# A change to a kernel

A Trainium2 kernel in raw Bass. Each change is traced through the code before it is run; then its result is given, and at the end why.

## The inputs

From the reference program:

~~~python
D_MODEL = 1024
BATCH = 1
SEQ = 256
DEPTH = 2
N_MIXERS = 2
Q_BLOCK = 128
ROPE_THETA = 10000.0
NORM_EPS = 1e-6
DIFF_HEAD_DIM = 64
DIFF_HEADS = D_MODEL // (2 * DIFF_HEAD_DIM)
DIFF_QK_WIDTH = DIFF_HEADS * 2 * DIFF_HEAD_DIM
DIFF_V_DIM = 2 * DIFF_HEAD_DIM
DIFF_V_WIDTH = DIFF_HEADS * DIFF_V_DIM
MLA_NOPE = 128
MLA_ROPE = 64
MLA_QK_DIM = MLA_NOPE + MLA_ROPE
MLA_V = 128
MLA_HEADS = D_MODEL // MLA_V
MLA_Q_LORA = 3 * D_MODEL // 8
MLA_KV_LORA = D_MODEL // 4
MLA_A_WIDTH = MLA_Q_LORA + MLA_KV_LORA + MLA_ROPE
N_GROUPS = 8
EXPERTS_PER_GROUP = 8
N_EXPERTS = N_GROUPS * EXPERTS_PER_GROUP
TOP_K = 2
EXPERT_FF = D_MODEL // 4
DEPTH_2 = 1
HEAD_DIM = 64
N_HEADS_SWA = D_MODEL // (2 * HEAD_DIM)
N_KV_SWA = max(1, N_HEADS_SWA // 4)
N_HEADS_FOX = D_MODEL // (2 * HEAD_DIM)
WINDOW = 128
BLOCK = 128
D_FF = ((8 * D_MODEL // 3 + 127) // 128) * 128
CONV_WIDTH = 3
EPS = 1e-6
NEG = -1e30
Q_A = N_HEADS_SWA * HEAD_DIM
KV_A = N_KV_SWA * HEAD_DIM
F_B = N_HEADS_FOX
def setup_inputs(seed=0):
    out = dict(first_inputs(seed))
    for name, value in second_inputs(seed + 1).items():
        if name != "x":
            out[name + "_2"] = value
    return out
def setup_inputs(seed=0):
    import zlib
    import numpy as np
    out = dict(_drawn_inputs(seed))
    spreads = {}
    factors = {'diff_lambda_k2': 4.106,
     'mla_q_a_norm': 5.603,
     'mla_kv_a_norm': 2.992,
     'mla_q_norm': 7.694,
     'mla_k_norm': 5.313,
     'moe_b_group': 3.882,
     'moe_b_expert': 3.93,
     'b_ada_2': 3.371,
     'g_attn_2': 7.717,
     'b_f_2': 3.42,
     'sinks_2': 170.309,
     'g_mlp_2': 4.803,
     'conv_b_2': 8.0}
    for name, (base, spread) in spreads.items():
        noise = np.random.default_rng([zlib.crc32(name.encode()), seed]).standard_normal(out[name].shape)
        drawn = base * np.exp(spread * noise) if base else spread * noise
        out[name] = __import__('jax').numpy.asarray(drawn.astype(out[name].dtype))
    for name, factor in factors.items():
        out[name] = (out[name] * factor).astype(out[name].dtype)
    return out
~~~

## The kernel

This version passes the check below. Parts that the changes do not touch are left out, as marked.

~~~python
import math
from contextlib import ExitStack
import numpy as np
import concourse.bass as bass
from concourse import mybir
ALU = mybir.AluOpType
ACT = mybir.ActivationFunctionType
F32 = mybir.dt.float32
I32 = mybir.dt.int32
AX = mybir.AxisListType.X
P = 128
S = 256
TT = S // P
D = 1024
DC = D // P
# ... lines 16 to 18 left out
NB = 512
# ... lines 20 to 32 left out
HEADS = 8
ROT = 64
MLA_Q, MLA_KV, MLA_QK, NOPE = 384, 256, 192, 128
# ... lines 36 to 39 left out
SPAN = 3 * P
# ... lines 41 to 71 left out
    before = (np.arange(P)[:, None] < np.arange(P)[None, :]).astype(np.float32)
# ... lines 73 to 77 left out
def build(nc, t, out):
    with ExitStack() as ctx:
# ... lines 80 to 86 left out
        def sem(name):
            return Signal(ctx.enter_context(nc.semaphore(name)))
        counted_up = {}
        def shared(kind, total):
            if kind not in counted_up:
                counted_up[kind] = [ctx.enter_context(nc.semaphore(kind)), 0]
            signal = Signal(*counted_up[kind])
            counted_up[kind][1] += total
            return signal
        X = sb("X", [P, TT, D])
        hn = sb("hn", [P, TT, D])
        hT = sb("hT", [P, DC, S])
        ring = sb("ring", [P, RING, UNIT])
        A = sb("A", [P, 8192])
        BC = sb("BC", [P, 10240])
        konst = sb("konst", [P, sum(KEPT.values())])
        pT = sb("pT", [P, 2 * SPAN])
        stat = sb("stat", [P, 512])
# ... lines 105 to 109 left out
        ident, ones, before = at["ident"], at["ones"], at["before"]
# ... lines 111 to 115 left out
        gains = sb("gains", [P, 2, 2, DC])
# ... lines 117 to 139 left out
        bank = [ctx.enter_context(nc.psum_tensor(f"bank{i}", [P, NB], F32)) for i in range(8)]
# ... lines 141 to 143 left out
        unit_done = sem("unit_done")
        dve_step, pool_step = sem("dve_step"), sem("pool_step")
# ... lines 146 to 169 left out
        def slot(u):
            s = units[u][2]
            return ring[:, s, :] if s < RING else BC[:, (s - RING) * UNIT:(s - RING + 1) * UNIT]
        def load_unit(sp, u):
            view, src, s, nth, earlier = units[u]
            if earlier is not None:
                sp.wait_ge(*unit_done(earlier + 1))
            sp.dma_start(view(slot(u)), src).then_inc(unit_full[s].sem, 16)
        def unit_here(pe, u):
            pe.wait_ge(*unit_full[units[u][2]](16 * units[u][3]))
        class Stage:
            tensor = vector = scalar = gpsimd = sync = staticmethod(lambda eng: None)
        def norm_stage(tile_ready, gain, shift=None, extra=(), late_root=False):
# ... lines 183 to 197 left out
            def scale(dve, tt):
# ... lines 199 to 212 left out
            def evac(eng, tt, scalar):
# ... lines 214 to 216 left out
                for k in range(4):
                    c = k + 4 * scalar
                    dst, ps = hT[:, c, tt * P:(tt + 1) * P], bank[4 + 2 * tt + scalar][:, k * P:(k + 1) * P]
# ... lines 220 to 235 left out
        def turned_tile(norm):
            def ready(pe, tt):
                if tt == 1:
                    norm.turn(pe, 1)
                norm.tile(pe, tt)
            return ready
        def close_tensor(pe, products, norm):
# ... lines 243 to 250 stand in the diff
            norm.evac(dve, 0, 0)
            products.add(dve, 1, 1)
            norm.scale(dve, 1)
            norm.evac(dve, 1, 0)
        def close_scalar(act, norm):
# ... lines 256 to 263 stand in the diff
            products.add(dve, 1, 1)
            norm.evac(dve, 1, 0)
        def close_tensor_short(pe, products, norm):
# ... lines 267 to 270 left out
        class OutStage:
# ... lines 272 to 284 left out
            def evac_heads(self, eng, tt, g):
                eng.wait_ge(*self.turned(2 * tt + g + 1))
                dst = hT[:, 4 * g:4 * g + 4, tt * P:(tt + 1) * P]
                ps = self.turn_bank(tt, g)[:, :].rearrange("p (c s) -> p c s", c=4)
# ... lines 289 to 297 left out
            def heads_in(self, pe, tt, c):
                pe.wait_ge(*(self.out_v if c >= 4 else self.out_a)(tt + 1))
            def pieces(self, pe, first, last):
# ... lines 301 to 306 stand in the diff
                                         stop=(c == DC - 1))
                    if c == DC - 1:
                        i.then_inc(self.summed.sem, 1)
            def product(self, pe, n):
                for u, view, cn, _ in self.blocks[n][1]:
# ... lines 312 to 317 left out
                    i.then_inc(unit_done.sem, 1)
            def add(self, dve, tt, n):
                if tt == 0:
                    dve.wait_ge(*self.summed(n + 1))
                else:
                    dve.wait_ge(*unit_done(self.blocks[n][1][-1][0] + 1))
                self.add_to(tt, n, bank[2 * (1 - tt) + n][:, :]).then_inc(self.added.sem, 1)
            def ready(self, eng, tt):
                eng.wait_ge(*self.added(2 * (tt + 1)))
            def tensor(self, pe, i, heads_ready):
                if self.heads_norm:
                    if i == HEADS - 1:
# ... lines 330 to 336 stand in the diff
                        self.turn_heads(pe, 0, 1, heads_ready)
                    counts = (0, 2, 2, 2, 2, 2, 2, 2)
                if i >= HEADS:
                    self.pieces(pe, sum(counts[:i - HEADS]), sum(counts[:i - HEADS + 1]))
                if i == 2 * HEADS - 1:
                    self.turn_heads(pe, 1, 0, heads_ready)
                    self.left = sum(counts)
# ... lines 344 to 346 left out
            def scalar(self, act, i):
                if i == (HEADS - 1 if self.heads_norm else HEADS):
                    self.evac_heads(act, 0, 0)
                if i == 2 * HEADS - 1:
                    self.evac_heads(act, 1, 0)
            def vector(self, dve, i):
                if self.heads_norm:
                    if i in (HEADS - 2, 2 * HEADS - 2):
                        self.heads_norm(dve, i // HEADS, 0)
                    if i == HEADS + 1:
# ... lines 357 to 362 stand in the diff
                self.evac_heads(dve, 1, 1)
        def project_stage(name, ready, lhs, blocks, evac, fold=None, sbanks=(0, 1, 2, 3)):
            st = Stage()
            copied = shared("product_copied", TT * len(blocks))
            def ps(n, tt):
# ... lines 368 to 370 left out
            def tensor(pe):
                for n, (w, parts) in enumerate(blocks):
                    if n >= 2:
                        pe.wait_ge(*copied(2 * (n - 1)))
                    total = sum(p[2] for p in parts)
                    for tiles in ([(0,), (1,)] if n == 0 else [(0, 1)]):
                        if n == 0:
                            ready(pe, tiles[0])
                        seen = 0
                        for u, view, cn, keep in parts:
                            unit_here(pe, u)
                            for tt in tiles:
                                for c in range(cn):
                                    i = nc.tensor.matmul(ps(n, tt)[:, 0:w], lhs(seen + c, tt), view(slot(u))[:, c, :],
                                                         start=(seen + c == 0), stop=(seen + c == total - 1))
                            seen += cn
                            if tiles[-1] == 1:
                                i.then_inc((unit_done if not keep else kept[0]).sem, 1)
# ... lines 389 to 395 left out
            def block_ready(eng, n):
                if n in kept_of:
                    eng.wait_ge(*kept[0](kept_of[n]))
                else:
                    eng.wait_ge(*unit_done(last_unit(n) + 1))
            def drain(eng):
                for n, (w, parts) in enumerate(blocks):
                    block_ready(eng, n)
                    for tt in range(TT):
                        evac(eng, n, tt, ps(n, tt)[:, 0:w]).then_inc(copied.sem, 1)
                    if fold:
                        fold(eng, n)
            st.tensor, st.drain, st.copied = tensor, drain, copied
# ... lines 409 to 423 left out
        def turn_stage(name, ready, jobs, scalar_only=False, fill_ready=None, bank0=4):
# ... lines 425 to 431 left out
            def tensor(pe):
                ready(pe)
                for f, fill in enumerate(fills):
                    if f >= 2:
                        left(pe, f - 2)
                    if fill_ready:
                        fill_ready(pe, f)
                    for k, (src, w, dst, scale) in enumerate(fill):
                        for tt in range(TT):
                            i = nc.tensor.transpose(bank[bank0 + f % 2][0:w, k * S + tt * P:k * S + (tt + 1) * P],
                                                    src(tt), ident)
                    i.then_inc(turned.sem, 1)
            def evac(eng, scalar):
                for f, fill in enumerate(fills):
# ... lines 446 to 448 left out
                    for k, (src, w, dst, scale) in enumerate(fill):
                        ps = bank[bank0 + f % 2][0:w, k * S:(k + 1) * S]
# ... lines 451 to 459 left out
            def vector(dve):
                evac(dve, False)
            def scalar(act):
                evac(act, True)
            def done(eng):
                eng.wait_ge(*out_v(by_scalar.count(False)))
                eng.wait_ge(*out_a(by_scalar.count(True)))
            st.tensor, st.vector, st.scalar, st.ready = tensor, vector, scalar, done
# ... lines 468 to 474 stand in the diff
            outs = 1 if mix else maps
            scored, masked, maxed = (shared("head_scored", maps * items), shared("head_masked", maps * items),
                                     shared("head_maxed", TT * sink))
            exped, mixed, turned = (shared("head_exped", items), shared("head_mixed", items if mix else 0),
                                    shared("head_turned", items))
            copied, summed, stored = (shared("head_copied", items), shared("head_summed", items),
# ... lines 481 to 489 left out
            def tensor(pe):
                ready(pe)
                def score(i):
# ... lines 493 to 498 stand in the diff
                            x = nc.tensor.matmul(scores(i, m)[:, 0:w], q(tt), k(0, w), start=(j == 0),
                                                 stop=(j == len(pairs) - 1))
                        x.then_inc(scored.sem, 1)
                def turn(i):
                    tt, h, w = place(i)
                    pe.wait_ge(*(mixed if mix else exped)(i + 1))
                    if i >= 1:
                        pe.wait_ge(*copied(i))
# ... lines 507 to 511 left out
                def sum_v(i):
                    tt, h, w = place(i)
                    pe.wait_ge(*copied(i + 1))
# ... lines 515 to 521 left out
                                                 start=(j == 0), stop=(j == tt))
                    x.then_inc(summed.sem, 1)
                for i in range(ahead):
# ... lines 525 to 538 stand in the diff
            def heads_out(eng, tt, g):
                if heads_ready:
                    heads_ready(eng, tt, g)
                else:
                    eng.wait_ge(*stored(HEADS * tt + 4 * g + 4))
            def vector(dve):
# ... lines 545 to 589 left out
                for i in range(items):
                    if i >= 1:
                        store(i - 1)
                    if i + 2 < items:
# ... lines 594 to 599 stand in the diff
            def scalar(act):
                def exps(i):
                    tt, h, w = place(i)
                    if h < sink:
                        act.wait_ge(*maxed(sink * tt + h + 1))
                    for m in range(maps):
                        if h >= sink:
                            act.wait_ge(*masked(maps * i + m + 1))
                        x = nc.scalar.activation(SC[:, i % 3, m, 0:w], SC[:, i % 3, m, 0:w], ACT.Exp, scale=-1.0,
                                                 bias=nmax[:, i % 3, m:m + 1], accum_out=den[:, i % 3, m:m + 1])
                    if h < sink:
                        x = nc.scalar.activation(dsink[:, i % 3, :], dsink[:, i % 3, :], ACT.Exp)
                    x.then_inc(exped.sem, 1)
                def copy(i):
                    tt, h, w = place(i)
                    act.wait_ge(*turned(i + 1))
                    if i >= 3:
                        act.wait_ge(*summed(i - 2))
                    nc.scalar.activation(turned_p[:, i % 3, 0:outs * w], turn_bank[:, 0:outs * w],
                                         ACT.Copy).then_inc(copied.sem, 1)
                exps(0)
                exps(1)
                for i in range(items):
                    copy(i)
                    if i + 2 < items:
# ... lines 625 to 630 stand in the diff
                    out.scalar(act, i)
                if squares:
                    act.wait_ge(*stored(items))
                    squares(act, items - 1)
# ... lines 635 to 639 left out
        def start_sync(sp):
            def ld(dst, src, signal=loaded):
                sp.dma_start(dst, src).then_inc(signal.sem, 16)
# ... lines 643 to 655 stand in the diff
            for k, name in enumerate(("q1", "k1", "q2", "k2")):
                ld(BC[:, k * ROT:(k + 1) * ROT], t["diff_lambda_" + name][0].partition_broadcast(P))
            ld(ccol, t["c_2"].rearrange("a (p c) -> p (a c)", c=DC))
            ld(subln, t["diff_subln"].rearrange("a p -> p a"))
# ... lines 660 to 666 left out
            for layer in range(2):
                ld(router_b[:, layer, 0:GROUPS], t["moe_b_group"][layer].partition_broadcast(P))
                ld(router_b[:, layer, GROUPS:], t["moe_b_expert"][layer].partition_broadcast(P))
            ld(gains2[:, 0, :], t["g_attn_2"].rearrange("(p c) -> p c", c=DC))
# ... lines 671 to 680 stand in the diff
        lam_exp = sem("lam_exp")
# ... lines 682 to 688 stand in the diff
            have_small(dve)
            l = BC[:, 0:4 * ROT].rearrange("p (k d) -> p k d", k=4)
            pr = BC[:, 4 * ROT:6 * ROT].rearrange("p (k d) -> p k d", k=2)
# ... lines 692 to 713 left out
        def setup_scalar(act):
# ... lines 715 to 717 left out
            nc.scalar.activation(csig, ccol, ACT.Exp, scale=-1.0).then_inc(lam_exp.sem, 1)
# ... lines 719 to 724 left out
        def square_qk(act, n):
            if n >= 4:
                return
            for tt in range(TT):
                j = 2 * n + tt
                act.wait_ge(*p1.copied(j + 1))
                if j >= 2:
                    act.wait_ge(*p1_ss(j - 1))
                nc.scalar.activation(sq1[:, j % 2, :], qkv[:, tt, n * NB:(n + 1) * NB], ACT.Square).then_inc(p1_sq.sem, 1)
# ... lines 734 to 744 left out
        def rope_vector(dve):
# ... lines 746 to 759 left out
            nc.vector.tensor_copy(stat[:, 8:9], stat[:, 64:65]).then_inc(p1_qk.sem, 1)
        def rope_gpsimd(pool):
            for j in range(8):
# ... lines 763 to 765 left out
                nc.gpsimd.tensor_tensor(stat[:, b:b + 8], stat[:, 96:104], half[:, 0:8], ALU.pow).then_inc(p1_rs.sem, 1)
# ... lines 767 to 774 left out
        class Conditioning:
# ... lines 776 to 787 left out
            def tensor(self, pe, h):
                for g, c, u in self.jobs[h]:
                    if c == 0 and g > self.g0:
                        pe.wait_ge(*self.copied(g - self.g0))
                    unit_here(pe, u)
                    for q in range(4):
                        i = nc.tensor.matmul(self.bank[32 * q:32 * q + 32, :], cond_c[:, c:c + 1].broadcast_to([P, 32]),
                                             slot(u)[:, q * NB:(q + 1) * NB], start=(c == 0), stop=(c == DC - 1))
                    i.then_inc(unit_done.sem, 1)
            def scalar(self, act, h):
                for g, c, u in self.jobs[h]:
                    if c < DC - 1:
                        continue
                    j = g - self.g0
                    act.wait_ge(*unit_done(u + 1))
                    if g > 0:
                        act.wait_ge(*self.stored(16 * j))
                    nc.scalar.activation(modrow[:, :], self.bank[:, :], ACT.Copy).then_inc(self.copied.sem, 1)
                    act.wait_ge(*self.copied(j + 1))
                    act.dma_start(mod_dram[g * UNIT:(g + 1) * UNIT].rearrange("(q n) -> q n", q=4),
                                  modrow[0:P:32, :]).then_inc(self.stored.sem, 16)
            def bank_read(self, eng):
                eng.wait_ge(*self.copied(self.total))
            def ready(self, eng):
                eng.wait_ge(*self.stored(16 * self.total))
# ... lines 813 to 832 left out
        def sub_norm(dve, tt, g):
            first = HEADS * tt + 4 * g
# ... lines 835 to 850 left out
        a1 = attention_stage("a1", a1_ready, [diff_head(h) for h in range(HEADS)], ROT ** -0.5, causal_bias, o1,
                             filler=cond1, mix=True, squares=sub_squares,
                             heads_ready=lambda eng, tt, g: eng.wait_ge(*n_out(2 * tt + g + 1)))
        def moe(layer, name, x_ready, x_free, filler, after_norm=None):
# ... lines 855 to 1086 left out
            def product(pe, tt, nb):
                nc.tensor.matmul(bank[2 * tt + nb][:, :], share[:, tt * P:(tt + 1) * P], yrow[:, nb * NB:(nb + 1) * NB],
                                 start=False, stop=True).then_inc(summed.sem, 1)
            def add(dve, tt, nb):
                dve.wait_ge(*summed(2 * tt + nb + 1))
                xs = X[:, tt, nb * NB:(nb + 1) * NB]
                nc.vector.tensor_tensor(xs, xs, bank[2 * tt + nb][:, :], ALU.add).then_inc(added.sem, 1)
# ... lines 1094 to 1279 left out
            def scalar(act):
                for tt in range(TT):
                    act.wait_ge(*nrm.rooted(tt + 1))
                    nc.scalar.activation(tokens_by_channel[:, tt, :, :], X[:, tt, :].rearrange("p (j c) -> p c j", c=DC),
                                         ACT.Copy, scale=nrm.rstd[:, tt:tt + 1]).then_inc(hn_ready.sem, 1)
# ... lines 1285 to 1287 left out
                nc.scalar.activation(stat[:, 9:10], half[:, 0:1], ACT.Copy).then_inc(f_down.sem, 1)
                def tokens(b):
                    act.wait_ge(*gathered(b + 1))
                    for c in range(4, DC):
                        i = nc.scalar.activation(xg[:, c, :], TOKENS[1][:, (c - 4) * P:(c - 3) * P], ACT.Identity,
                                                 scale=gain[:, c:c + 1])
# ... lines 1294 to 1297 left out
                def block(b, m, kind, following, i=None):
                    act.wait_ge(*after_gates(m, kind))
                    nc.scalar.activation(eb[:, 0, :], GATE[:, 0:FF], ACT.Exp, scale=-1.0).then_inc(exped.sem, 1)
# ... lines 1301 to 1307 left out
                    nc.scalar.activation(yrow[:, NB:D], SIDE[1][:, :], ACT.Copy).then_inc(rows_a.sem, 1)
# ... lines 1309 to 1315 left out
                with act.If(over > 0):
                    with act.Fori(0, E * WINDOWS) as n:
                        act.wait_ge(*f_up(n + 1))
                        nc.scalar.activation(eb[0:CAP, 0, :], GATE[0:CAP, 0:FF], ACT.Exp, scale=-1.0).then_inc(f_exp.sem, 1)
                        act.wait_ge(*f_turned(n + 1))
                        copy_hidden(CAP).then_inc(f_hT.sem, 1)
            def sync(sp):
                def load(m, w, expert, i=None):
                    u = base + m
                    s, earlier = units[u][2], units[u][4]
                    if m < RING or i is not None or m >= RING + EXTRA:
                        sp.wait_ge(*unit_done(earlier + 1 if i is None else i * (12 * PER) + (earlier + 1)))
                    expert_src = w[bass.ds(expert, 1), :, :].rearrange("e (p c) n -> p (e c n)", p=P)
                    sp.dma_start(slot(u), expert_src).then_inc(unit_full[s].sem, 16)
# ... lines 1330 to 1342 left out
                sp.wait_ge(*ordered(1))
# ... lines 1344 to 1376 left out
        m1 = moe(0, "m1", o1.ready, a1.ready, cond2)
        m1_units = (m1_base, m1_base + 3 * E)
        n2 = norm_stage(m1.ready, gains[:, 0, 1, :], late_root=True)
        A_WIDTH = MLA_Q + MLA_KV + ROT
        def copy_a(eng, n, tt, ps):
# ... lines 1382 to 1388 stand in the diff
            act.wait_ge(*pa.copied(2 * k + 2))
            for tt in range(TT):
                nc.scalar.activation(BC[:, k * 1024 + tt * 512:k * 1024 + tt * 512 + b - a], hn[:, tt, a:b], ACT.Square,
                                     accum_out=stat[:, 64 + 2 * k + tt:65 + 2 * k + tt]).then_inc(a_sq.sem, 1)
        pa = project_stage("pa", turned_tile(n2), hT_lhs, square_units(t["mla_w_a"][0], A_WIDTH), copy_a, latent_scalar)
        def latent_gpsimd(pool):
# ... lines 1395 to 1425 stand in the diff
        kv_src = t["mla_w_kvb"][0].rearrange("(p c) n -> p c n", c=2)
        kv_blocks = []
# ... lines 1428 to 1432 left out
        def q_left(pe, tt):
            pe.wait_ge(*pq.copied(8))
# ... lines 1435 to 1442 left out
        def heads_scalar(act, items):
            for j in items:
                x, qk, tt = l_items[j]
                act.wait_ge(*l_pe(2))
                act.wait_ge(*(pkv if qk else pq).copied(j % 8 // 2 * 2 + 2))
# ... lines 1448 to 1452 left out
        def heads_gpsimd(pool):
            for j in range(len(l_items)):
# ... lines 1455 to 1458 left out
                nc.gpsimd.tensor_tensor(stat[:, b:b + n], mean, half[:, 0:n], ALU.pow).then_inc(l_rs.sem, 1)
# ... lines 1460 to 1485 left out
        def l_turn(name, x, k, **how):
# ... lines 1487 to 1490 left out
            return turn_stage(name, lambda pe: pe.wait_ge(*l_qk(8 * k + 8)), jobs, **how)
        t4q = l_turn("t4q", q_l, 0, scalar_only=True)
        t4k = l_turn("t4k", k_l, 1, bank0=6)
        def rotary_zero_gpsimd(pool):
            m1.ready(pool, 1)
            pool.wait_ge(*n2.rooted(TT))
            nc.gpsimd.memset(BC[ROT:P, 16 * S:32 * S], 0.0).then_inc(pe_zeroed.sem, 1)
# ... lines 1498 to 1509 left out
        m2 = moe(1, "m2", o2.ready, a2.ready, cond3, lambda pool: conditioning_gpsimd(pool))
# ... lines 1511 to 1529 left out
        n3 = norm_stage(m2.ready, modc[:, 1, :], shift=modc[:, 0, :], extra=[(mod_ready, 1)])
        z = A[:, 0:TT * HYB_IN].rearrange("p (t n) -> p t n", t=TT)
        QA, KA, VA, QB, KB, VB, FB = 0, 512, 640, 768, 1280, 1792, 2304
        in_src = t["w_in_2"].rearrange("(p c) n -> p c n", c=DC)
        def wide_unit(a):
            return a.rearrange("p (c n) -> p c n", c=DC)
# ... lines 1536 to 1544 left out
        pz = project_stage("pz", turned_tile(n3), hT_lhs, z_blocks, copy_z)
        kT = BC[:, 0:6 * S].rearrange("p (j s) -> p j s", s=S)
        qT = BC[:, 6 * S:14 * S].rearrange("p (j s) -> p j s", s=S)
        turned_units = [kv_unit] + [z_unit(col) for col in (QA, QA + 2 * P, QB, QB + 2 * P, KB, KB + 2 * P)]
# ... lines 1549 to 1572 stand in the diff
                for kv in range(2):
                    for side in range(2):
                        i = copy(kT[side * ROT:(side + 1) * ROT, kv, :], ps[kv * ROT:(kv + 1) * ROT, 0:S])
            elif f <= 4:
                i = copy(qT[:, 2 * (f - 1):2 * f, :], pairs)
            else:
                i = copy(kT[:, 2 * (f - 4):2 * (f - 4) + 2, :], pairs)
            i.then_inc((z_out_a if f % 2 else z_out_v).sem, 1)
# ... lines 1581 to 1590 left out
        def tables_gpsimd(pool):
            m2.ready(pool, 1)
            pool.wait_ge(*n3.rooted(TT))
            pool.dma_start(upto, later["upto"]).then_inc(table3.sem, 16)
            pool.dma_start(dist, later["dist"]).then_inc(table3.sem, 16)
        def forget_vector(dve):
            dve.wait_ge(*pz.copied(2))
# ... lines 1598 to 1612 left out
            nc.vector.tensor_copy(fT, bank[7][0:HEADS, 0:S]).then_inc(fx_rows.sem, 1)
            channels_evac(dve, 4)
            for b in range(4):
# ... lines 1616 to 1622 stand in the diff
            act.wait_ge(*fx(2))
            nc.scalar.activation(f_abs, f_abs, ACT.Ln).then_inc(fx_log.sem, 1)
        def forget_sums(pe):
# ... lines 1626 to 1636 left out
        def forget_spread(pe):
            pe.wait_ge(*fx_rows(1))
            for h in range(HEADS):
                i = nc.tensor.matmul(bank[4 + h // 2][:, (h % 2) * S:(h % 2 + 1) * S],
                                     ident[0:HEADS, h:h + 1].broadcast_to([HEADS, P]), fT, start=True, stop=True)
                if h % 2:
# ... lines 1643 to 1650 stand in the diff
            k0 = h // 2 if h < SWA_PAIRS else 2 + h - SWA_PAIRS
            def part(m):
                a, b = m * ROT, (m + 1) * ROT
# ... lines 1654 to 1659 left out
        pT3 = BC[:, 14 * S:20 * S]
        hbias = BC[:, 20 * S:24 * S].rearrange("p (b m s) -> p b m s", b=2, m=2)
        def bias_gpsimd(pool):
            pool.wait_ge(*fx_out(4))
            pool.wait_ge(*table3(32))
            for i in range(TT * HEADS):
                tt, h = i // HEADS, i % HEADS
                if i >= 2:
                    pool.wait_ge(*a3.masked(2 * i - 2))
# ... lines 1669 to 1679 left out
                    nc.gpsimd.tensor_tensor(own, own, at["causal"][:, 0:P], ALU.add).then_inc(bias_ready.sem, 1)
        def bias3(i, m, dve):
# ... lines 1682 to 1689 stand in the diff
        def gate_gpsimd(pool, k):
            m = (2, 5)[k]
            pool.dma_start(gate_rows[k], mod_dram[m * D:(m + 1) * D].partition_broadcast(P)).then_inc(gate_in[k].sem, 16)
            pool.dma_start(gate_bias[k], t["b_ada_2"][m * D:(m + 1) * D].partition_broadcast(P)).then_inc(gate_in[k].sem, 16)
        def gate_vector(dve, k):
            dve.wait_ge(*gate_in[k](32))
            dv.done(nc.vector.tensor_tensor(gate_rows[k], gate_rows[k], gate_bias[k], ALU.add))
        def gated(k):
            def add(tt, n, ps):
                xs = X[:, tt, n * NB:(n + 1) * NB]
                product = scratch[k][:, n * NB:(n + 1) * NB]
                dv.done(nc.vector.tensor_tensor(product, ps, gate_rows[k][:, n * NB:(n + 1) * NB], ALU.mult))
                return nc.vector.tensor_tensor(xs, xs, product, ALU.add)
# ... lines 1703 to 1709 stand in the diff
        up_src = t["w_up_2"].rearrange("(p c) n -> p c n", c=DC)
        down_src = t["w_down_2"].rearrange("(c p) n -> p c n", p=P)
        up_units = [[plan(lambda a: a.rearrange("p (c n) -> p c n", c=DC), up_src[:, :, c0 + j * 256:c0 + (j + 1) * 256])
                     for c0 in (DFF, 0)] for j in range(PAIRS)]
        down_units = [plan(lambda a: a.rearrange("p (c n) -> p c n", c=2), down_src[:, 2 * j:2 * j + 2, :])
# ... lines 1715 to 1721 stand in the diff
        ev = A[:, 5120:5632].rearrange("p (b s) -> p b s", b=2)
        raw_copied, raw_used, g_conv, g_exp, hid3 = (sem("raw_copied"), sem("raw_used"), sem("g_conv"), sem("g_exp"),
# ... lines 1724 to 1730 stand in the diff
            pool.dma_start(cw_rows[:, 3, :], t["conv_b_2"].rearrange("(b p) -> b p", p=P)).then_inc(cw_in.sem, 16)
        def gate2_gpsimd(pool):
            o3.ready(pool, 1)
            gate_gpsimd(pool, 1)
            pool.dma_start(g_fin, t["g_final_2"].partition_broadcast(P)).then_inc(fin_in.sem, 16)
        def mlp_tensor(pe):
# ... lines 1737 to 1741 left out
            for j in range(PAIRS):
                for h in range(2):
# ... lines 1744 to 1756 left out
                    i.then_inc(unit_done.sem, 1)
# ... lines 1758 to 1772 left out
        def mlp_scalar(act):
            for j in range(PAIRS):
                for h in range(2):
                    n = 2 * j + h
                    act.wait_ge(*unit_done(up_units[j][h] + 1))
                    if j >= 2:
                        act.wait_ge(*raw_used(n - 3))
                    nc.scalar.activation(raw[:, j % 2, h, :], bank[n % 4][:, :], ACT.Copy).then_inc(raw_copied.sem, 1)
                act.wait_ge(*g_conv(j + 1))
                nc.scalar.activation(ev, yv[:, 0, :, :], ACT.Exp, scale=-1.0).then_inc(g_exp.sem, 1)
        def mlp_vector(dve):
# ... lines 1784 to 1787 left out
            for j in range(PAIRS):
                for h in range(2):
# ... lines 1790 to 1803 left out
                    if h == 0:
                        dve.wait_ge(*raw_used(2 * j + 1))
                        nc.vector.tensor_copy(stat[:, 14:15], stat[:, 64:65]).then_inc(g_conv.sem, 1)
# ... lines 1807 to 1819 left out
        last_sq, last_rs, result = shared("sum_sq", 2), shared("sum_rs", 2), sem("result")
        def last_scalar(act):
            for tt in range(TT):
                act.wait_ge(*out_added(2 * tt + 2))
                nc.scalar.activation(hn[:, tt, :], X[:, tt, :], ACT.Square,
                                     accum_out=stat[:, tt:tt + 1]).then_inc(last_sq.sem, 1)
# ... lines 1826 to 1839 left out
        def _(sp):
# ... lines 1841 to 1849 left out
            for tt in range(TT):
                sp.wait_ge(*result(tt + 1))
                sp.dma_start(out[0, tt * P:(tt + 1) * P, :], hn[:, tt, :]).then_inc(final_out.sem, 16)
            sp.wait_ge(*final_out(16 * TT))
        @block.gpsimd
        def _(pool):
# ... lines 1856 to 1861 left out
            n2.root(pool)
            rotary_zero_gpsimd(pool)
            latent_gpsimd(pool)
            heads_gpsimd(pool)
# ... lines 1866 to 1873 stand in the diff
        @block.scalar
        def _(act):
            for tt in range(TT):
                n1.square(act, tt)
# ... lines 1878 to 1885 left out
            pa.drain(act)
# ... lines 1887 to 1892 left out
            close_scalar(act, m2.norm)
            m2.scalar(act)
# ... lines 1895 to 1901 stand in the diff
            mlp_scalar(act)
            last_scalar(act)
# ... lines 1904 to 1909 stand in the diff
            rope_vector(dve)
            t1.vector(dve)
# ... lines 1912 to 1920 stand in the diff
            a2.vector(dve)
# ... lines 1922 to 1936 stand in the diff
            a1.tensor(pe)
            close_tensor(pe, o1, m1.norm)
            m1.tensor(pe)
# ... lines 1940 to 1961 left out
def kernel(**inputs):
# ... lines 1963 to 1966 left out
    for name in INPUTS:
        a = np.ascontiguousarray(inputs[name])
        arrays["in_" + name] = a
        tensors[name] = nc.dram_tensor("in_" + name, a.shape, mybir.dt.from_np(a.dtype), kind="ExternalInput").ap()
    arrays["in_constants"] = shape_constants()
    tensors["constants"] = nc.dram_tensor("in_constants", arrays["in_constants"].shape, F32,
# ... lines 1973 to 1977 left out
~~~

## The check

Each version is built for the chip and then run in the instruction-level simulator with its race detector on. The run must end, and the outputs must be finite and agree with the reference within bounds. A version can fail by a data race, a semaphore race, a deadlock, NaN or inf, wrong values, a read of memory that it has not written, or a refusal by the build. The simulator fills memory that was never written with NaN and refuses most reads of bytes that still belong to an earlier tile.

## Change 1, to the kernel above

~~~diff
--- before.py
+++ after.py
@@ -243,8 +243,9 @@
             products.product(pe, 0)
             norm.turn(pe, 0)
             products.product(pe, 1)
-        def close_vector(dve, products, norm):
-            products.add(dve, 0, 0)
+        def close_vector(dve, products, norm, first_added=True):
+            if not first_added:
+                products.add(dve, 0, 0)
             products.add(dve, 0, 1)
             norm.scale(dve, 0)
             products.add(dve, 1, 0)
@@ -256,8 +257,9 @@
             for tt in range(TT):
                 norm.square(act, tt)
                 norm.evac(act, tt, 1)
-        def close_vector_late(dve, products, norm):
-            products.add(dve, 0, 0)
+        def close_vector_late(dve, products, norm, first_added=True):
+            if not first_added:
+                products.add(dve, 0, 0)
             products.add(dve, 0, 1)
             products.add(dve, 1, 0)
             norm.evac(dve, 0, 0)
@@ -301,6 +303,8 @@
                 for k in range(first, last):
                     g, n, c = k // 8, k // 4 % 2, 4 * (k // 8) + k % 4
                     self.heads_in(pe, 0, c)
+                    if n:
+                        self.heads_in(pe, 0, DC - 1)
                     u, view = self.blocks[n][1][g][0:2]
                     unit_here(pe, u)
                     i = nc.tensor.matmul(bank[2 + n][:, :], hT[:, c, 0:P], view(slot(u))[:, c % 4, :], start=(c == 0),
@@ -330,7 +334,7 @@
                         self.turn_heads(pe, 0, 0, heads_ready)
                     if i == HEADS + 2:
                         self.turn_heads(pe, 0, 1, heads_ready)
-                    counts = (0, 0, 0, 3, 3, 3, 2, 1)
+                    counts = (2, 2, 0, 2, 2, 2, 1, 1)
                 else:
                     if i == HEADS:
                         self.turn_heads(pe, 0, 0, heads_ready)
@@ -357,6 +361,8 @@
                         self.heads_norm(dve, 0, 1)
                 if i == (HEADS + 2 if self.heads_norm else HEADS):
                     self.evac_heads(dve, 0, 1)
+                if i == 2 * HEADS - 1:
+                    self.add(dve, 0, 0)
             def vector_end(self, dve):
                 if self.heads_norm:
                     self.heads_norm(dve, 1, 1)
@@ -468,7 +474,7 @@
             return st
         SC = BC[:, 8192:8192 + 6 * S].rearrange("p (b m s) -> p b m s", b=3, m=2)
         def attention_stage(name, ready, heads, scale, bias, out, filler=None, mix=False, sink=0, squares=None,
-                            turned_in=pT, heads_ready=None):
+                            turned_in=pT, heads_ready=None, beside=None):
             st = Stage()
             items = TT * HEADS
             maps = len(heads[0][0])
@@ -493,6 +499,8 @@
                     tt, h, w = place(i)
                     if i >= ahead:
                         pe.wait_ge(*masked(maps * (i - ahead + 1)))
+                    if beside:
+                        beside.keys_ready(pe, i)
                     for m in range(maps):
                         pairs = heads[h][0][m]
                         for j, (q, k) in enumerate(pairs):
@@ -525,14 +533,18 @@
                     score(i)
                 if filler:
                     filler.tensor(pe, 0)
+                if beside:
+                    beside.tensor(pe, 0)
                 for i in range(items):
                     if i + ahead < items:
                         score(i + ahead)
                     turn(i)
                     if filler and i + 1 < HEADS:
                         filler.tensor(pe, i + 1)
-                    if filler and i + 1 == HEADS:
+                    if filler and i == HEADS + 2:
                         filler.bank_read(pe)
+                    if beside:
+                        beside.tensor(pe, i + 1)
                     out.tensor(pe, i, heads_out)
                     sum_v(i)
                 out.tensor_end(pe, heads_out)
@@ -594,6 +606,8 @@
                         mask(i + 2)
                     if i + 1 < items:
                         weigh(i + 1)
+                    if beside:
+                        beside.vector(dve, i)
                     out.vector(dve, i)
                 store(items - 1)
                 out.vector_end(dve)
@@ -625,6 +639,8 @@
                         exps(i + 2)
                     if filler and i < HEADS:
                         filler.scalar(act, i)
+                    if beside:
+                        beside.scalar(act, i)
                     if squares and i >= 1:
                         act.wait_ge(*stored(i))
                         squares(act, i - 1)
@@ -643,13 +659,15 @@
                 if signal is loaded:
                     n_loaded[0] += 16
             x = t["x"][0].rearrange("(t p) d -> p t d", p=P)
-            for tt in range(TT):
-                ld(X[:, tt, :], x[:, tt, :], x_in[tt])
-            ld(ident, t["constants"][:, 0:P], first)
+            ld(ident, t["constants"][:, 0:P], x_in[0])
+            ld(X[:, 0, :], x[:, 0, :], x_in[0])
             ld(gains[:, 0, :, :], t["attn_norm"].rearrange("l (p c) -> p l c", c=DC), first)
-            ld(gains[:, 1, :, :], t["ffn_norm"].rearrange("l (p c) -> p l c", c=DC), first)
-            for u in range(4):
+            for u in range(2):
                 load_unit(sp, u)
+            ld(X[:, 1, :], x[:, 1, :], x_in[1])
+            for u in range(2, 4):
+                load_unit(sp, u)
+            ld(gains[:, 1, :, :], t["ffn_norm"].rearrange("l (p c) -> p l c", c=DC))
             ld(konst[:, P:], t["constants"][:, P:sum(KEPT.values())])
             ld(BC[:, 384:384 + ROT], t["diff_q_norm"][0].partition_broadcast(P))
             ld(BC[:, 448:448 + ROT], t["diff_k_norm"][0].partition_broadcast(P))
@@ -671,10 +689,11 @@
             ld(gains2[:, 1, :], t["g_mlp_2"].rearrange("(p c) -> p c", c=DC))
             ld(f_bias, t["b_f_2"].partition_broadcast(P))
             assert n_loaded[0] == N_SMALL
-        N_SMALL = 16 * 23
+        N_SMALL = 16 * 24
         first = sem("first")
-        N_FIRST = 16 * 3
+        N_FIRST = 16
         x_in = [sem(f"x_in{tt}") for tt in range(TT)]
+        cleared = sem("cleared")
         w_in = t["diff_w_in"][0]
         in_blocks = square_units(w_in, 3072)
         set_up = sem("set_up")
@@ -682,7 +701,7 @@
         lam_dot = sem("lam_dot")
         def have_small(eng):
             eng.wait_ge(*loaded(N_SMALL))
-        n1 = norm_stage(lambda eng, tt: eng.wait_ge(*x_in[tt](16)), gains[:, 0, 0, :], extra=[(first, N_FIRST)],
+        n1 = norm_stage(lambda eng, tt: eng.wait_ge(*x_in[tt](16 * (2 - tt))), gains[:, 0, 0, :], extra=[(first, N_FIRST)],
                         late_root=True)
         qkv = A[:, 0:TT * 3072].rearrange("p (t n) -> p t n", t=TT)
         def setup_vector(dve):
@@ -1382,7 +1401,7 @@
             n2.have_root(eng)
             return nc.scalar.activation(hn[:, tt, n * NB:n * NB + ps.shape[1]], ps, ACT.Copy, scale=n2.rstd[:, tt:tt + 1])
         pe_zeroed = sem("pe_zeroed")
-        a_sq, a_rs, a_scaled = shared("sum_sq", 4), shared("sum_rs", 2), shared("sum_out", 2)
+        a_sq, a_rs = shared("sum_sq", 4), shared("sum_rs", 2)
         a_parts = [(0, MLA_Q), (MLA_Q, MLA_Q + MLA_KV)]
         def latent_scalar(act, k):
             a, b = a_parts[k]
@@ -1395,31 +1414,28 @@
             pool.wait_ge(*pe_zeroed(1))
             for k, (a, b) in enumerate(a_parts):
                 pool.wait_ge(*a_sq(2 * k + 2))
-                r = stat[:, 72 + 2 * k:74 + 2 * k]
+                r = stat[:, 448 + 2 * k:450 + 2 * k]
                 po.done(nc.gpsimd.tensor_scalar(r, stat[:, 64 + 2 * k:66 + 2 * k], 1.0 / (b - a), EPS, ALU.mult, ALU.add))
                 nc.gpsimd.tensor_tensor(r, r, half[:, 0:TT], ALU.pow).then_inc(a_rs.sem, 1)
-        def latent_vector(dve):
-            for k, (a, b) in enumerate(a_parts):
-                dve.wait_ge(*a_rs(k + 1))
-                for tt in range(TT):
-                    i = nc.vector.tensor_scalar(hn[:, tt, a:b], hn[:, tt, a:b], stat[:, 72 + 2 * k + tt:73 + 2 * k + tt],
-                                                None, ALU.mult)
-                i.then_inc(a_scaled.sem, 1)
         cT = BC[:, 8192:8192 + 5 * S].rearrange("p (c s) -> p c s", c=5)
-        t3 = turn_stage("t3", lambda pe: pe.wait_ge(*a_scaled(1)),
+        t3 = turn_stage("t3", lambda pe: pe.wait_ge(*pa.copied(2)),
                         [(lambda tt, c=c: hn[:, tt, c:MLA_Q:3], P, cT[:, c, :], mla_gain[:, c:c + 1]) for c in range(3)] +
                         [(lambda tt, c=c: hn[:, tt, MLA_Q + c:MLA_Q + MLA_KV:2], P, cT[:, 3 + c, :],
                           mla_gain[:, 3 + c:4 + c]) for c in range(2)],
-                        fill_ready=lambda pe, f: pe.wait_ge(*a_scaled(1 if f == 0 else 2)))
+                        fill_ready=lambda pe, f: pe.wait_ge(*pa.copied(2 if f == 0 else 4)))
         q_l = A[:, 0:3072].rearrange("p (t h d) -> p t h d", t=TT, h=HEADS)
         k_l = A[:, 3072:6144].rearrange("p (t h d) -> p t h d", t=TT, h=HEADS)
         v_l = A[:, 6144:8192].rearrange("p (t h d) -> p t h d", t=TT, h=HEADS)
         def copy_q(eng, n, tt, ps):
-            return nc.scalar.activation(q_l[:, tt, 2 * n:2 * n + 2, :], ps.rearrange("p (h d) -> p h d", h=2), ACT.Copy)
+            eng.wait_ge(*a_rs(1))
+            return nc.scalar.activation(q_l[:, tt, 2 * n:2 * n + 2, :], ps.rearrange("p (h d) -> p h d", h=2), ACT.Copy,
+                                        scale=stat[:, 448 + tt:449 + tt])
         def copy_kv(eng, n, tt, ps):
             kv = ps.rearrange("p (h d) -> p h d", h=2)
-            nc.scalar.activation(k_l[:, tt, 2 * n:2 * n + 2, 0:NOPE], kv[:, :, 0:NOPE], ACT.Copy)
-            return nc.scalar.activation(v_l[:, tt, 2 * n:2 * n + 2, :], kv[:, :, NOPE:], ACT.Copy)
+            eng.wait_ge(*a_rs(2))
+            r = stat[:, 450 + tt:451 + tt]
+            nc.scalar.activation(k_l[:, tt, 2 * n:2 * n + 2, 0:NOPE], kv[:, :, 0:NOPE], ACT.Copy, scale=r)
+            return nc.scalar.activation(v_l[:, tt, 2 * n:2 * n + 2, :], kv[:, :, NOPE:], ACT.Copy, scale=r)
         pq = project_stage("pq", lambda pe, tt: t3.ready(pe), lambda c, tt: cT[:, c, tt * P:(tt + 1) * P],
                            square_units(t["mla_w_qb"][0], 1536, kc=3, per=3, nb=2 * MLA_QK), copy_q,
                            lambda act, n: heads_scalar(act, (2 * n, 2 * n + 1)))
@@ -1549,24 +1565,49 @@
         z_out_v, z_out_a = sem("z_out_v"), sem("z_out_a")
         def z_left(eng, f):
             eng.wait_ge(*(z_out_a if f % 2 else z_out_v)(f // 2 + 1))
+        def channel_bank(f):
+            return bank[(2, 3, 0, 1, 2, 3, 2)[f]]
+        def channel_block(pe, f, b):
+            u = turned_units[f]
+            unit_here(pe, u)
+            w = wide_unit(slot(u))
+            for c in range(DC):
+                i = nc.tensor.matmul(channel_bank(f)[:, b * S:(b + 1) * S], w[:, c, b * P:(b + 1) * P],
+                                     hT[:, c, :], start=(c == 0), stop=(c == DC - 1))
+            if f == 0 or b == 1:
+                i.then_inc(unit_done.sem, 1)
         def channels_tensor(pe):
-            for f, u in enumerate(turned_units):
+            for f in range(5):
                 if f < 4:
                     pe.wait_ge(*pz.copied(4 if f < 2 else 6))
                 else:
                     z_left(pe, f - 4)
-                unit_here(pe, u)
-                w = wide_unit(slot(u))
                 for b in range(1 if f == 0 else 2):
-                    for c in range(DC):
-                        i = nc.tensor.matmul(bank[(2 + f) % 4][:, b * S:(b + 1) * S], w[:, c, b * P:(b + 1) * P],
-                                             hT[:, c, :], start=(c == 0), stop=(c == DC - 1))
-                i.then_inc(unit_done.sem, 1)
+                    channel_block(pe, f, b)
                 if f in (2, 3, 4):
                     (forget_sums, forget_turn, forget_spread)[f - 2](pe)
+        class ForgetKeys:
+            def tensor(self, pe, i):
+                if i < 4:
+                    f = 5 + i // 2
+                    if i % 2 == 0:
+                        z_left(pe, f - 4 if f == 5 else 4)
+                    channel_block(pe, f, i % 2)
+            def scalar(self, act, i):
+                if i == 0:
+                    channels_evac(act, 5)
+            def vector(self, dve, i):
+                if i == 2:
+                    channels_evac(dve, 6)
+            def keys_ready(self, pe, h):
+                if h == SWA_PAIRS:
+                    z_left(pe, 5)
+                if h == SWA_PAIRS + 2:
+                    z_left(pe, 6)
+        forget_keys = ForgetKeys()
         def channels_evac(eng, f):
             eng.wait_ge(*unit_done(turned_units[f] + 1))
-            ps = bank[(2 + f) % 4]
+            ps = channel_bank(f)
             copy = (lambda dst, src: nc.scalar.activation(dst, src, ACT.Copy)) if f % 2 else nc.vector.tensor_copy
             pairs = ps[:, :].rearrange("p (j s) -> p j s", j=2)
             if f == 0:
@@ -1616,7 +1657,6 @@
                 dve.wait_ge(*fx_spread(b + 1))
                 nc.vector.tensor_copy(fk[:, 2 * b:2 * b + 2, :], bank[4 + b][:, :].rearrange("p (h s) -> p h s", h=2)
                                       ).then_inc(fx_out.sem, 1)
-            channels_evac(dve, 6)
         def forget_scalar(act):
             act.wait_ge(*fx(1))
             nc.scalar.activation(f_abs, f_abs, ACT.Exp, scale=-1.0).then_inc(fx_exp.sem, 1)
@@ -1643,8 +1683,8 @@
                     i.then_inc(fx_spread.sem, 1)
         def z_ready(pe):
             pe.wait_ge(*pz.copied(6))
-            z_left(pe, 5)
-            z_left(pe, 6)
+            z_left(pe, 3)
+            z_left(pe, 4)
             pe.wait_ge(*fx_out(4))
         SWA_PAIRS = HEADS // 2
         def head_pair(h):
@@ -1682,8 +1722,8 @@
             dve.wait_ge(*bias_ready(2 * i + m + 1))
             return hbias[:, i % 2, m, 0:P * (i // HEADS + 1)]
         gate_in = [sem("gate1_in"), sem("gate2_in")]
-        gate_rows = [A[:, 0:D], A[:, 5632:5632 + D]]
-        gate_bias = [A[:, D:2 * D], A[:, 6656:6656 + D]]
+        gate_rows = [BC[:, 6144:6144 + D], A[:, 5632:5632 + D]]
+        gate_bias = [BC[:, 7168:7168 + D], BC[:, 6144:6144 + D]]
         scratch = [A[:, 2048:3072], BC[:, 7168:8192]]
         g_fin = A[:, 0:D]
         fin_in = sem("fin_in")
@@ -1703,7 +1743,7 @@
             return add
         o3 = OutStage(square_units(t["w_out_2"], D, order="(c p)"), gated(0))
         a3 = attention_stage("a3", z_ready, [head_pair(h) for h in range(HEADS)], ROT ** -0.5, bias3, o3, sink=SWA_PAIRS,
-                             turned_in=pT3)
+                             turned_in=pT3, beside=forget_keys)
         n4 = norm_stage(o3.ready, modc[:, 3, :], shift=modc[:, 2, :])
         FB_ = DFF // P
         PAIRS = FB_ // 2
@@ -1715,7 +1755,7 @@
                       for j in range(PAIRS)]
         hidT3 = BC[:, 0:FB_ * S].rearrange("p (b s) -> p b s", b=FB_)
         cw3 = BC[:, 5632:5632 + 4 * 2 * FB_].rearrange("p (k b) -> p k b", k=4)
-        cw_rows = BC[0:2 * FB_, 6144:6144 + 4 * P].rearrange("p (k c) -> p k c", k=4)
+        cw_rows = BC[0:2 * FB_, 9728:9728 + 4 * P].rearrange("p (k c) -> p k c", k=4)
         cw_in, cw_turned3, cw_out = sem("cw_in"), sem("cw_turned3"), sem("cw_out")
         raw = A[:, 2048:4096].rearrange("p (j h n) -> p j h n", j=2, h=2)
         yv = A[:, 4096:5120].rearrange("p (h b s) -> p h b s", h=2, b=2)
@@ -1724,7 +1764,7 @@
                                                      sem("hid3"))
         down_done, out_added = sem("down_done"), sem("out_added")
         def gate1_gpsimd(pool):
-            a3.ready(pool)
+            m2.ready(pool, 1)
             gate_gpsimd(pool, 0)
             for k in range(3):
                 pool.dma_start(cw_rows[:, k, :], t["conv_w_2"][k].rearrange("(b p) -> b p", p=P)).then_inc(cw_in.sem, 16)
@@ -1866,8 +1906,8 @@
             m2.gpsimd(pool)
             n3.root(pool)
             tables_gpsimd(pool)
+            gate1_gpsimd(pool)
             bias_gpsimd(pool)
-            gate1_gpsimd(pool)
             n4.root(pool)
             gate2_gpsimd(pool)
             last_gpsimd(pool)
@@ -1895,7 +1935,7 @@
             close_scalar(act, n3)
             pz.drain(act)
             forget_scalar(act)
-            for f in (1, 3, 5):
+            for f in (1, 3):
                 channels_evac(act, f)
             a3.scalar(act)
             close_scalar(act, n4)
@@ -1904,6 +1944,7 @@
         @block.vector
         def _(dve):
             dv.eng = dve
+            nc.vector.memset(hT[:, 0:2, :], 0.0).then_inc(cleared.sem, 1)
             for tt in range(TT):
                 n1.evac(dve, tt, 0)
             setup_vector(dve)
@@ -1912,9 +1953,8 @@
             a1.vector(dve)
             close_vector_late(dve, o1, m1.norm)
             m1.vector(dve)
-            close_vector_late(dve, m1, n2)
+            close_vector_late(dve, m1, n2, first_added=False)
             fold_rope(1)
-            latent_vector(dve)
             t3.vector(dve)
             heads_vector(dve)
             t4k.vector(dve)
@@ -1922,15 +1962,17 @@
             close_vector_late(dve, o2, m2.norm)
             m2.vector(dve)
             conditioning_vector(dve)
-            close_vector(dve, m2, n3)
+            close_vector(dve, m2, n3, first_added=False)
             forget_vector(dve)
+            gate_vector(dve, 0)
             a3.vector(dve)
-            gate_vector(dve, 0)
             close_vector(dve, o3, n4)
             mlp_vector(dve)
         @block.tensor
         def _(pe):
-            pe.wait_ge(*first(N_FIRST))
+            pe.wait_ge(*cleared(1))
+            for _ in range(2):
+                nc.tensor.matmul(bank[7][:, :], hT[:, 0, 0:P], hT[:, 0:2, :].rearrange("p c s -> p (c s)"), start=True, stop=True)
             n1.turn(pe, 0)
             p1.tensor(pe)
             t1.tensor(pe)
~~~

### Trace

1. The hunks in order.
 - `close_vector` and `close_vector_late`: `products.add(dve, 0, 0)` is now skipped by default; only m1 (into n2) and m2 (into n3) pass `first_added=False`.
 - `pieces`: for n = 1, an added `heads_in(pe, 0, DC - 1)`.
 - `counts` for the heads_norm case: new values, with sum 12 instead of 10.
 - `OutStage.vector`: `self.add(dve, 0, 0)` at i = 15, touching bank 2, X and, for o3, `scratch[0]`.
 - `attention_stage`: a `beside` object, and `filler.bank_read` at i = 10 instead of 7.
 - `start_sync`: loads reordered; `x_in[0]` now carries ident and X tile 0; N_SMALL 24×16; N_FIRST 16.
 - Latent: the scaling of hn is removed and r (stat 448:452) goes into `copy_q` and `copy_kv`.
 - Forget keys: channels 5 and 6 move into a3, in banks 3 and 2; `z_ready` waits on evacuations 3 and 4.
 - `gate_rows[0]` and `gate_bias[0]` go to BC 6144:8192, `gate_bias[1]` to BC 6144:7168, `cw_rows` to BC 9728:10240; `scratch` is unchanged.
 - `gate1_gpsimd` waits `m2.ready` and runs before `bias_gpsimd`; `gate_vector(dve, 0)` precedes `a3.vector`.
 - Vector start: a memset of hT and `cleared`; Tensor start: two warm-up matmuls into bank 7.

2. Does the early add keep its count? For o1, o2 and o3 the call `add(0,0)` happens once in `vector` and is skipped in the close. It still comes first among the adds, so `added` runs in the same order. m1 and m2 have their own `add`, not called by an OutStage, hence `first_added=False`. The counts agree.

3. Is `summed(1)` reachable when DVE waits for it at i = 15? `i.then_inc(self.summed.sem, 1)` fires at c = 7.
 - n = 0 reaches c = 7 at k = 11, since k//8 = 1 and k%4 = 3.
 - With heads_norm, counts (2,2,0,2,2,2,1,1) give running sums 2,4,4,6,8,10,11,12, so k = 11 is issued at i = 15.
 - Without heads_norm, (0,2,2,2,2,2,2,2) gives 0,2,4,6,8,10,12,14, so k = 10 and 11 are issued at i = 14.
 - Both come before `sum_v(15)` in the Tensor stream and need no later DVE work of that tile beyond its heads. No hang appears here.

4. The added heads_in for n = 1: k = 4 first comes at i = 11 in both tables. It needs out_v(1), from `evac_heads(dve, 0, 1)` at vector i = 10 (heads_norm) or 8. Its turn is issued at i = 10 or 8. It is ordered and does not circle.

5. What does the early add write for o3? `o3 = OutStage(..., gated(0))`, so `add_to` is
 `product = scratch[k][:, n * NB:(n + 1) * NB]` followed by `tensor_tensor(product, ps, gate_rows[k]..., ALU.mult)`.
 With k = 0, n = 0, `scratch[0] = A[:, 2048:3072]` and the write covers A[2048:2560] on all partitions. Before the change this ran only in `close_vector`, after `a3.vector` had ended, including `store(15)`. Now it runs inside iteration 15 of a3. Is A[2048:2560] still in use by a3?

6. `z = A[:, 0:TT * HYB_IN]` viewed as `(t n)`. The offsets run to FB = 2304, plus 8 forget gates, so HYB_IN = 2312. Tile 0 of z is A[0:2312]. VB starts at 1792, and fox values are 8 × 64 = 512 columns, to 2304. Fox pairs are h = 4..7, so pair 6 has columns 2048:2176 and pair 7 has 2176:2304. The value slice inside `head_pair` is left out, but no other home for the fox values is printed, and the VB offset names this one. So the scratch write covers tile 0's values of pairs 6 and 7.

7. Who reads them last? Items run i = 8·tt + h, so item 14 is (1, 6) and item 15 is (1, 7). `sum_v` accumulates j = 0..tt (`start=(j == 0), stop=(j == tt)`), so item 15 reads tile 0's values, A[2176:2304].

8. Is the DVE write behind that read? DVE iteration 15 by hand:
 - `store(14)`, which takes the result of `sum_v(14)`.
 - i + 2 = 17 and i + 1 = 16: no mask, no weigh.
 - `beside.vector(dve, 15)`: does nothing.
 - `out.vector(dve, 15)`: `add(0,0)`, waiting `self.summed(1)` of o3.
 - Only after the loop, `store(15)`.
 Tensor by hand: iteration 14 issues pieces 10 and 11 (o3's summed becomes 1), then `sum_v(14)`; iteration 15 issues `turn(15)`, `out.tensor(15)`, then `sum_v(15)`, which waits `copied(16)` from ScalarE.
 The add's wait is met at iteration 14 of Tensor. `store(14)` settles item 14, which protects columns 2048:2176. Nothing on DVE before the add waits for the summed count of item 15. The engines are independent streams ordered only by semaphores, as the Trainium skill's architecture overview states.

9. Could another wait cover it? `gate_in[0]` is now waited for before `a3.vector`, and its load rests on `m2.ready(pool, 1)`; formerly the load rested on `a3.ready(pool)`. The `dv.done` in the add concerns DVE itself. In the other direction, `sum_v(15)` waits only on ScalarE's copy of the turned weights, which depends on item 15's weigh, done at DVE iteration 14. Neither side waits for the other, so the DVE write of A[2176:2304] and the PE read are unordered. The likely schedule puts the write first, giving wrong values as well, but the detector meets the unordered pair.

10. The rest, briefly.
 - Forget keys: f = 5 in bank 3 waits `z_left(1)`, the last printed channel user (f = 1); f = 6 in bank 2 waits `z_left(4)`, its last (f = 4). `keys_ready` at h = 4 and 6 precedes the scores that read them; with `score(4)` issued around i = 2, ScalarE's i = 0 evacuation precedes it, and f = 6 is evacuated at DVE i = 2. No circle shows.
 - `x_in[0]` waits 32 for two DMAs, a full total, so it does not pass early; `x_in[1]` waits 16.
 - N_SMALL gains one load (gains[:, 1]), N_FIRST loses two. Consistent.
 - Warm-up matmuls read hT[:, 0:2, :], written by the memset behind `cleared(1)`: 512 columns, one bank.
 - Latent: a per-token scale commutes with the projection and per-channel gain; `copy_q` waits a_rs(1), `copy_kv` a_rs(2). Other users of stat 448:452 are not printed.
 - BC: hbias ends at 6144, SC spans 8192:9728, so gate and cw_rows miss both.
 - `bank_read` at i = 10 depends on the filler's bank, a line left out.

11. Weighing: the one fault followed to the end is the early `add(0,0)` in o3, whose product lands in `scratch[0]` over the tile 0 values that `sum_v(15)` still reads. It rests on the left-out slice in `head_pair`, with the offsets pointing firmly there. The forecast is a data race on SBUF buffer A between DVE and PE, met before any comparison of values.

Verdict before the run: it fails with a data race (chance of passing: 12 in 100).

### Result

The version failed with a data race.

~~~text
RaceCondition: Single-core race (core 0)
READ(A) without proper synchronization with prior op WRITE(A) which is DVE instruction #1269, but this READ is only synchronized with DVE instructions through #1268.
Prior Instruction I-5122 : DVE TensorTensor wait:S[block_summed]>=5 out=[dt.float32@A_set+2048:[[8192, 128], [1, 512]]] in=[dt.float32@bank2_set:[[512, 128], [1, 512]], dt.float32@BC_set+6144:[[10240, 128], [1, 512]]] op=AluOpType.mult  update:S[dve_step]++1
Current Instruction I-9444 :  PE Matmult wait:S[head_stored]>=47 out=[dt.float32@bank6_set:[[512, 128], [1, 64]]] in=[dt.float32@A_set+2176:[[8192, 128], [1, 64]], dt.float32@BC_set+3584:[[10240, 128], [1, 128]]] start_tensor_calc=True stop_tensor_calc=False tile_size=(128, 128) tile_position=(0, 0) 
~~~

## Trying a fix

Step 8 found this fault. The WRITE, DVE #1269 at A+2048 over 512 columns, is its early add; the READ, PE Matmult at A+2176 over 64 columns, is `sum_v(15)`. `head_stored` 47 is 32 for two earlier stages plus 15, so item 15 is unprotected.

~~~diff
--- before.py
+++ after.py
@@ -1725,5 +1725,5 @@
         gate_rows = [BC[:, 6144:6144 + D], A[:, 5632:5632 + D]]
         gate_bias = [BC[:, 7168:7168 + D], BC[:, 6144:6144 + D]]
-        scratch = [A[:, 2048:3072], BC[:, 7168:8192]]
+        scratch = [BC[:, 7168:8192], BC[:, 7168:8192]]
         g_fin = A[:, 0:D]
         fin_in = sem("fin_in")
~~~

The product now lands in BC 7168:8192, `gate_bias[0]`, dead once `gate_vector(dve, 0)` has run ahead of a3. It misses pT3, hbias ending at 6144, `gate_rows[0]` ending at 7168 and SC from 8192. Both scratch users are DVE, with `gated(0)` finished first, and no semaphore count moves. Remaining risks are a left-out user of those columns and faults beyond item 15, such as the moved `cw_rows`; a pass is likely. Chance of passing: 83 in 100.

The patched version passed the check.

The run bears out the cause: with the product off A the check passes, including the later norm, MLP and final stages; the patched version was not run on a chip. The patch cures the fault by removing the shared bytes and adds no wait. It keeps the early add. It gives up the separate homes: `scratch[0]` and `scratch[1]` are now one range, safe through DVE's own waits (`dv.done`). No hunk was tested alone.

## Why change 1 failed

The deciding rule is that bytes may be overwritten only behind the last read of their old values, on whatever engine that read runs. A wait that ends at item 14's store gives nothing to item 15, and the write comes right after that store in the DVE stream.

The passing kernel made this add in `close_vector`, after `store(15)`, which takes item 15's sum.

A chip could be harmed likewise: the Trainium skill's architecture page says engines synchronize only through semaphores and calls unsynced access to the same memory a real hazard. Chip timing: not run.

The trace in hindsight. Steps 5 to 9 decided it. False steps:
- Step 1, "sum 12 instead of 10": the old counts (0, 0, 0, 3, 3, 3, 2, 1) also sum to 12.
- Step 9, "`sum_v(15)` waits only on ScalarE's copy": the Matmult also carries a wait on `head_stored`, a DVE wait that still stops before the write.
- Step 9, "depends on item 15's weigh": a3 has `mix=False`, so the printed wait of `turn` is `exped`.

Step 6 rested on the left-out `head_pair` slice; the read at A+2176 confirms it. Step 9's "likely schedule puts the write first" was a guess, though the message does name the write as the prior instruction. Step 10's "around i = 2" rests on a left-out `ahead`. The first result does not settle other users of stat 448:452; the patched version's pass does, for the simulator.

To carry over. When a step is moved earlier, list every range of bytes it writes, temporaries included. For each range, find the ordering that puts the write behind the last use of the old contents on any engine, its own included, or give the write bytes that nothing still uses.
